# A change to a kernel

A Trainium2 kernel in Tile for eight cores. Each change is traced through the code before it is run; then its result is given, and at the end why.

## The inputs

From the reference program:

~~~python
D_MODEL = 1024
BATCH = 1
SEQ = 512
DEPTH = 2
CHUNK = 64
EPS = 1e-6
NEG_INF = -1e30
N_BRANCH = 3
BR_WIDTH = 512
SGU_BLOCK = 128
SGU_GROUPS = 8
SGU_GROUP_DIM = BR_WIDTH // SGU_GROUPS
MLA_HEADS = 8
MLA_NOPE = 64
MLA_ROPE = 32
MLA_V = 64
MLA_QK = MLA_NOPE + MLA_ROPE
MLA_Q_RANK = 256
MLA_KV_RANK = 128
ROPE_BASE = 10000.0
Q_BLOCK = 128
CA_HEADS = 8
CA_HEAD_DIM = BR_WIDTH // CA_HEADS
LEFT_CHUNKS = 8
BAND = (LEFT_CHUNKS + 1) * CHUNK
REL_CLIP = 128
IN_WIDTHS = (BR_WIDTH, BR_WIDTH, BR_WIDTH,
             MLA_Q_RANK, MLA_KV_RANK, MLA_ROPE, BR_WIDTH,
             BR_WIDTH, BR_WIDTH, BR_WIDTH, BR_WIDTH,
             N_BRANCH * D_MODEL)
D_IN = sum(IN_WIDTHS)
kernel_name = "hybrid_sgu_mla_chunkattn_streaming"
_drawn_inputs = setup_float32
def setup_float32(seed: int = 0) -> dict:
    key = jax.random.key(0)
    ks = jax.random.split(key, 16)
    f32 = jnp.float32
    L, D = DEPTH, D_MODEL
    nrm = lambda k, shape, s: jax.random.normal(k, shape, f32) * s
    return {
        "x": jax.random.normal(ks[0], (BATCH, SEQ, D), f32),
        "w_in": nrm(ks[1], (L, D, D_IN), D ** -0.5),
        "pre_g": 1.0 + nrm(ks[2], (L, D), 0.1),
        "post_g": 1.0 + nrm(ks[3], (L, D), 0.1),
        "sgu_ln_g": 1.0 + nrm(ks[4], (L, BR_WIDTH), 0.1),
        "sgu_ln_b": nrm(ks[5], (L, BR_WIDTH), 0.02),
        "sgu_w": nrm(ks[6], (L, SGU_GROUPS, SGU_BLOCK, SGU_BLOCK), SGU_BLOCK ** -0.5),
        "sgu_b": 1.0 + nrm(ks[7], (L, SGU_GROUPS, SGU_BLOCK), 0.1),
        "mla_q_norm_g": 1.0 + nrm(ks[8], (L, MLA_Q_RANK), 0.1),
        "mla_kv_norm_g": 1.0 + nrm(ks[9], (L, MLA_KV_RANK), 0.1),
        "mla_w_uq": nrm(ks[10], (L, MLA_Q_RANK, MLA_HEADS * MLA_QK), MLA_Q_RANK ** -0.5),
        "mla_w_ukv": nrm(ks[11], (L, MLA_KV_RANK, MLA_HEADS * (MLA_NOPE + MLA_V)), MLA_KV_RANK ** -0.5),
        "ca_rel_bias": nrm(ks[12], (L, CA_HEADS, 2 * REL_CLIP + 1), 0.5),
        "w_branch": nrm(ks[13], (L, N_BRANCH, BR_WIDTH, D), BR_WIDTH ** -0.5),
        "gate_b": nrm(ks[14], (L, N_BRANCH, D), 0.1),
        "w_out": nrm(ks[15], (L, D, D), D ** -0.5),
    }
def setup_float32(seed=0):
    import zlib
    import numpy as np
    out = dict(_drawn_inputs(seed))
    spreads = {}
    factors = {'sgu_ln_b': 4.672, 'mla_q_norm_g': 4.733, 'mla_kv_norm_g': 2.946}
    for name, (base, spread) in spreads.items():
        noise = np.random.default_rng([zlib.crc32(name.encode()), seed]).standard_normal(out[name].shape)
        drawn = base * np.exp(spread * noise) if base else spread * noise
        out[name] = __import__('jax').numpy.asarray(drawn.astype(out[name].dtype))
    for name, factor in factors.items():
        out[name] = (out[name] * factor).astype(out[name].dtype)
    return out
def setup_inputs():
    return {k: jnp.asarray(v).astype(jnp.bfloat16) for k, v in setup_float32(0).items()}
~~~

## The kernel

This version passes the check below. Parts that the changes do not touch are left out, as marked.

~~~python
import numpy as np
import concourse.bass as bass
from concourse.replica_groups import CoreAddress, get_dma_mask_from_physical, logical_to_physical_core_id
from concourse import mybir
BF = mybir.dt.bfloat16
F32 = mybir.dt.float32
H16 = mybir.dt.float16
AF = mybir.ActivationFunctionType
ALU = mybir.AluOpType
AX = mybir.AxisListType
W = ("core_a", "core_b", "hbm")
G = [list(range(8))]
EPS = 1e-6
DEPTH = 4
L = 2
OFF = dict(u=0, v=512, za=1024, lat=1536, zb=1952, q=2464, k=2976, vc=3488, zc=4000, g=4512)
def input_shard_spec():
    return {
        "x": (None, W, None),
        "sgu_w": (None, W, None, None),
        "sgu_b": (None, W, None),
        "sgu_ln_g": (None, W),
        "sgu_ln_b": (None, W),
        "mla_w_uq": (None, None, W),
        "mla_w_ukv": (None, None, W),
        "ca_rel_bias": (None, W, None),
    }
# ... lines 28 to 32 left out
    mask = np.zeros((128, 128), np.float32)
# ... lines 34 to 42 left out
def kernel(tc, ins, outs):
# ... lines 44 to 51 left out
    pool_e = nc.gpsimd
    pe = nc.tensor
    import contextlib
    with contextlib.ExitStack() as st:
        st.enter_context(nc.allow_non_contiguous_dma(reason="small strided parameter loads"))
        P = st.enter_context(tc.sbuf_pool(name="persist", bufs=1))
        Wk = st.enter_context(tc.sbuf_pool(name="work", bufs=2))
        W3 = st.enter_context(tc.sbuf_pool(name="work3", bufs=3))
        W1 = st.enter_context(tc.sbuf_pool(name="work1", bufs=1))
# ... lines 61 to 64 left out
        ps_o = st.enter_context(tc.psum_pool(name="ps_o", bufs=1))
        st.enter_context(tc.manual_schedule(engines={mybir.EngineType.PE, mybir.EngineType.DVE, mybir.EngineType.Activation, mybir.EngineType.Pool, mybir.EngineType.SP}))
        def T(shape, dt, name):
            return P.tile(shape, dt, name=name)
        def big(name, dt=F32, shape=(128, 512)):
            return ps_big.tile(list(shape), dt, name=name, tag="big")
# ... lines 71 to 75 left out
        pair = T([128, 128], F32, "pair")
        for h, q in enumerate((sp, act)):
            q.dma_start(out=x0[h * 64:(h + 1) * 64, :], in_=ins["x"][0, :, h * 512:(h + 1) * 512])
        pool_e.dma_start(out=cb[:], in_=cb_d[:, :])
        pool_e.dma_start(out=pgr[:], in_=ins["pre_g"].rearrange("l (k p) -> (l k) p", p=128))
        pgo = T([2 * L, 512], BF, "pgo")
        wlat = {l: T([128, 8, 416], BF, f"wlat{l}") for l in range(L)}
        act.dma_start(out=wlat[0][:, 0:2, :], in_=ins["w_in"][0, 0:256, OFF["lat"]:OFF["lat"] + 416].rearrange("(k p) c -> p k c", p=128))
        scr = nc.dram_tensor("relx", [L, 512], BF)
        rel = ins["ca_rel_bias"]
        pool_e.dma_start(out=scr[:, 0:257], in_=rel[:, 0, :])
        pool_e.dma_start(out=scr[:, 257:384].unsqueeze(2), in_=rel[:, 0, 256:257].unsqueeze(2).to_broadcast((L, 127, 1)))
        warm_act = T([128, 1], F32, "warm_act")
        def act_table(fn):
            act.activation(warm_act[:], wz[:, 0:1], fn)
        act_table(AF.Sqrt)
        ident, anti, mask = cb[:, 0:128], cb[:, 128:256], cb[:, 256:384]
        half = T([128, 128], BF, "half")
        dve.memset(half[:], 512.0)
        qTc = T([128, 512], H16, "qTc")
        kTc = T([128, 512], H16, "kTc")
        vc = T([128, 4, 128], H16, "vc")
        vm = T([128, 4, 128], H16, "vm")
        vh = T([128, 4, 128], BF, "vh")
        lnb_a = T([128, L, 128], BF, "lnb")
        far = T([128, 512], H16, "far")
        for t in (qTc[64:128, :], kTc[64:128, :], vc[:, :, 64:128], vm[:, :, 64:128], vh[:, :, 64:128], lnb_a[:, :, 64:128]):
            dve.memset(t, 0.0)
        for a, b in ((0, 64), (64, 0)):
            dve.tensor_tensor(pair[:, a:a + 64], ident[:, a:a + 64], ident[:, b:b + 64], op=ALU.add)
        dve.tensor_scalar(pair[:], pair[:], 1.0 / 1024, None, op0=ALU.mult)
        mhalf = T([128, 8], F32, "mhalf")
        dve.memset(mhalf[:], -0.5)
# ... lines 109 to 113 left out
        def warm(t, n, cols=512):
            for _ in range(n):
                pe.matmul(t[:, 0:cols], wz[:], wz[:].unsqueeze(1).to_broadcast((128, cols // 128, 128)), start=True, stop=True)
        lat0 = ps_o.tile([128, 512], F32, name="lat", tag="o")
        warm(lat0, 6)
        preg = T([128, L, 8], BF, "preg")
        sel = T([2 * L, L, 128], BF, "sel")
        ident16 = T([128, 128], H16, "ident16")
        w = ins["w_in"]
        whead, wg, wbr, wout = {}, {}, {}, {}
        par = {}
        chain = []
        hold = []
        hold_dve = []
        def ld(out, in_):
            x = sp.dma_start(out=out, in_=in_)
            while hold:
                tc.add_manual_dep(x.ins, hold.pop().ins.name, mybir.DependencyInfo(mybir.DependencyClass.Sync, mybir.DependencyReason.DATA), reason="weights behind an exchange")
            if len(chain) >= DEPTH:
                tc.add_manual_dep(x.ins, chain[-DEPTH].ins.name, mybir.DependencyInfo(mybir.DependencyClass.Sync, mybir.DependencyReason.DATA), reason="weight queue depth")
            chain.append(x)
            return x
        def load_lat(l, k0=0, k1=8):
            src = w[l, :, OFF["lat"]:OFF["lat"] + 416].rearrange("(k p) c -> p k c", p=128)
            for k in range(k0, k1, 2):
                ld(wlat[l][:, k:k + 2, :], src[:, k:k + 2, :])
        def load_head(l, names):
            if l not in whead:
                whead[l] = W1.tile([128, 8, 512], BF, name=f"whead{l}", tag=f"whead{l}")
            for nm in names:
                i = ["q", "k", "u", "za", "zb", "zc", "v", "vc"].index(nm)
                ld(whead[l][:, :, i * 64:(i + 1) * 64],
                   w[l, :, bass.ds(pid * 64 + OFF[nm], 64)].rearrange("(k p) c -> p k c", p=128))
        def load_gate(l):
            wg[l] = T([128, 8, 384], BF, f"wg{l}")
            for k in (0, 2, 4, 6):
                ld(wg[l][:, k:k + 2, :], w[l, k * 128:(k + 2) * 128, bass.ds(pid * 384 + OFF["g"], 384)].rearrange("(k p) c -> p k c", p=128))
        def load_br(l, n, a=0, b=4):
            if a == 0:
                wbr[l, n] = T([128, 4, 1024], BF, f"wbr{l}_{n}")
            src = ins["w_branch"][l, n].rearrange("(R i1 i0) d -> i1 R i0 d", R=8, i1=4)
            for i1 in range(a, b):
                ld(wbr[l, n][:, i1, :], src[i1])
        def load_out(l, p0, p1):
            if p0 == 0:
                wout[l] = W1.tile([128, 2, 8, 2, 256], BF, name="wout")
            for p in range(p0, p1):
                c, k, h = p % 4 // 2, 4 * (p // 4), p % 2
                n = h * 512 + c * 256
                ld(wout[l][:, c, k:k + 4, h, :], ins["w_out"][l, k * 128:(k + 4) * 128, n:n + 256].rearrange("(k p) n -> p k n", p=128))
        def sm(name, shape, src, dt=BF):
            t = T(shape, dt, name)
            sp.dma_start(out=t[:], in_=src)
            return t
# ... lines 168 to 173 left out
        for i in range(L):
            sp.dma_start(out=rows[6 + 3 * i:9 + 3 * i, :], in_=ins["gate_b"].rearrange("l n d -> l (n d)")[i, bass.ds(pid * 384, 384)].rearrange("(m p) -> m p", p=128))
        def load_rows():
            act.dma_start(out=rc_a[64:68, :], in_=rel[:, 0, 256:257].rearrange("l o -> o l").to_broadcast((4, L)))
            act.dma_start(out=rows[0:4, :], in_=ins["mla_q_norm_g"].rearrange("l (k p) -> (l k) p", p=128))
            act.dma_start(out=rows[4:6, :], in_=ins["mla_kv_norm_g"][:, :])
            act.dma_start(out=pgo[:], in_=ins["post_g"].rearrange("l (h c) -> (l h) c", h=2))
        load_head(0, ["vc", "v"])
        cols_a = T([128, 12], F32, "cols_a")
# ... lines 183 to 187 left out
        sgb_a = T([64, L, 128], BF, "sgb")
        lng_a = T([64, L], BF, "lng")
        pg_a = T([128, L, 512], BF, "postg")
        def load_hank(l):
            sp.dma_start(out=H_a[:, l, :, :], in_=bass.AP(tensor=scr[:, :].tensor, offset=1 + 512 * l, ap=[[1, 128], [128, 2], [1, 128]]))
        def load_up(l):
            sp.dma_start(out=wuq_a[:, l, :, 0:96], in_=ins["mla_w_uq"][l].rearrange("(k p) c -> p k c", p=128))
            sp.dma_start(out=wukv_a[:, l, :], in_=ins["mla_w_ukv"][l])
        def load_ws(l):
            sp.dma_start(out=ws_a[:, l, :], in_=ins["sgu_w"][l, 0])
        def spread_post(l):
            pp = ps_pt.tile([128, 512], F32, name="pp", tag="pt")
            pe.matmul(pp[:], sel[:, l], pgo[:], start=True, stop=True)
            act.copy(pg_a[:, l, :], pp[:])
        def load_after(l):
            if l == 0:
                load_hank(0)
                load_lat(0, 2, 8)
                load_head(0, ["u", "za"])
                load_head(0, ["zb", "zc"])
                load_gate(0)
                load_up(0)
                sp.dma_start(out=chcs[64:128, :], in_=ch_d[:, :])
                load_ws(0)
            elif l == 2:
                load_br(0, 0)
                sp.dma_start(out=lnb_a[:, :, 0:64], in_=ins["sgu_ln_b"][:, :].unsqueeze(0).to_broadcast((128, L, 64)))
                sp.dma_start(out=sgb_a[:], in_=ins["sgu_b"].rearrange("l o t -> o l t").to_broadcast((64, L, 128)))
                sp.dma_start(out=lng_a[:], in_=ins["sgu_ln_g"].rearrange("l c -> c l"))
                load_br(0, 2)
                load_br(0, 1)
                load_out(0, 0, 1)
            elif l == 1:
                load_lat(1, 6, 8)
                load_head(1, ["u", "za"])
                load_up(1)
                load_head(1, ["zb", "zc"])
                load_gate(1)
                load_br(1, 0, 0, 1)
            else:
                load_br(1, 0, 1, 4)
                load_br(1, 2)
                load_br(1, 1)
                load_out(1, 0, 1)
        def prep(l):
            d = par[l]
            pt = ps_pt.tile([128, 512], BF, name="pt_ws", tag="pt")
            pe.transpose(pt[:, 0:128], ws_a[:, l], ident)
            wsT = T([128, 128], BF, f"wsT{l}")
            d["wsT"] = wsT
            dve.tensor_copy(wsT[:], pt[:, 0:128])
            pool_e.affine_select(out=wsT[:], in_=wsT[:], pattern=[[1, 128]], compare_op=ALU.is_ge, fill=0.0, base=0, channel_multiplier=-1)
            lngf = T([64, 1], F32, f"lngf{l}")
            pool_e.tensor_copy(lngf[:], lng_a[:, l:l + 1])
            d["lng"] = lngf
        def prep_g(l):
            d = par[l]
            gbh = T([128, 3], F32, f"gbh{l}")
            d["gbh"] = gbh
            pool_e.tensor_scalar(gbh[:], cols_a[:, 6 + 3 * l:9 + 3 * l], 0.5, None, op0=ALU.mult)
        def prep_up(l):
            d = par[l]
            wuq = wuq_a[:, l]
            pool_e.tensor_copy(wuq[:, :, 96:112], wuq[:, :, 80:96])
            pool_e.tensor_copy(wuq[:, :, 112:128], wuq[:, :, 64:80])
            d["wuq"], d["wukv"] = wuq, wukv_a[:, l]
        def prep2(l):
            d = par[l]
            pw = ps_pt.tile([128, 512], F32, name="pw", tag="pt")
            pe.matmul(pw[:, 0:128], lnb_a[:, l], d["wsT"][:], start=True, stop=True)
            B2 = T([64, 128], F32, f"B2{l}")
            dve.tensor_tensor(B2[:], pw[0:64, 0:128], sgb_a[:, l], op=ALU.add)
            d["B2"] = B2
        def prep_lat(l):
            lg = T([128, 4], F32, f"lg{l}")
            pool_e.memset(lg[:], 1.0)
            pool_e.tensor_copy(lg[:, 0:1], cols_a[:, 2 * l:2 * l + 1])
            pool_e.tensor_copy(lg[:, 2:3], cols_a[:, 2 * l + 1:2 * l + 2])
            pool_e.tensor_copy(lg[:, 1:2], cols_a[:, 4 + l:5 + l])
            return lg
        def prep_bias(l):
            pb = ps_pt.tile([128, 512], F32, name="pb_rel", tag="pt")
            for i in range(2):
                pe.matmul(pb[:, i * 128:(i + 1) * 128], H_a[:, l, 1 - i, :], anti, start=True, stop=True)
            bias = T([128, 256], BF, f"bias{l}")
            if l == 0:
                act.copy(bias[:, 0:128], pb[:, 0:128])
                hold_dve.append(lambda: dve.tensor_tensor(bias[:, 128:256], pb[:, 128:256], mask, op=ALU.add))
            else:
                act.copy(bias[:], pb[:, 0:256])
                pool_e.tensor_tensor(bias[:, 128:256], bias[:, 128:256], mask, op=ALU.add)
            return bias
        def far_rows(l, eng):
            rcf = T([128, 1], F32, f"rcf{l}")
            eng.tensor_copy(rcf[64:68], rc_a[64:68, l:l + 1])
            eng.tensor_scalar(kTc[64:68, :], far[64:68, :], rcf[64:68], None, op0=ALU.mult)
        def block_rows():
            for t in (qTc, far):
                pool_e.memset(t[64:68, :], 1.0)
            pool_e.affine_select(out=qTc[64:68, :], in_=qTc[64:68, :], pattern=[[1, 512]], compare_op=ALU.is_ge, fill=0.0, base=0, channel_multiplier=-128)
            pool_e.affine_select(out=qTc[64:68, :], in_=qTc[64:68, :], pattern=[[-1, 512]], compare_op=ALU.is_ge, fill=0.0, base=127, channel_multiplier=128)
            pool_e.affine_select(out=far[64:68, :], in_=far[64:68, :], pattern=[[-1, 512]], compare_op=ALU.is_ge, fill=0.0, base=-129, channel_multiplier=128)
        def rms_first(a, name):
            tot = ps_s.tile([128, 512], F32, name=f"tot_{name}", tag="s")
            pe.matmul(tot[:, 0:1], pair[:], a, start=True, stop=False)
            return tot
        def rms_small(ss_ap, name, tot):
            pe.matmul(tot[:, 0:1], pair[:], ss_ap[1], start=False, stop=True)
            a = Wk.tile([128, 1], F32, name="rms_a")
            act.activation(a[:], tot[:, 0:1], AF.Sqrt, bias=epst[:])
            r = Wk.tile([128, 1], F32, name="rms_r")
            x = dve.reciprocal(r[:], a[:])
            return r, x
        class Fill:
            def __init__(self):
                self.q = []
            def add(self, fn):
                self.q.append(fn)
            def __call__(self, n):
                for _ in range(min(n, len(self.q))):
                    self.q.pop(0)()
        lgs, biases, fins = {}, {}, []
        def layer_body(l, x_h, x_b, lat, xq):
            H = H16
            xr = [W1.tile([128, 2, 8, 64], BF, name=f"xr{h}", tag=f"xr{h}") for h in range(4)]
            xs = W1.tile([128, 8, 512], H, name="xs", tag="xs")
            xrep = T([128, 8, 64], BF, f"xrep{l}")
            latT = T([128, 3, 8, 64], H, f"latT{l}")
            kT = W1.tile([128, 512], H, name="kT")
# ... lines 317 to 321 left out
            with tc.collective(replica_groups=G, shared_outs=outs_, sems=13) as cc:
                sems = list(cc.sems)
                def send(pairs, **kw):
                    s = sems.pop(0)
                    m = 0
                    for (dst, src), pat in pairs:
                        m += cc.remote_dma_broadcast_einops(dst, src, remote_sem=s, **pat)
                    return lambda: cc.wait_inc(s, m, acquire=[dst for (dst, _), _ in pairs])
                return layer_in(l, x_h, x_b, lat, xq, send, xr, xs, xrep, latT, kT, krr, vsr, gr, yr)
        def layer_in(l, x_h, x_b, lat, xq, send, xr, xs, xrep, latT, kT, krr, vsr, gr, yr):
            H = H16
            KS = (0, 4, 1, 5, 2, 6, 3, 7)
            def raw(k):
                return xr[k % 4][:, k // 4].rearrange("p R t -> p (R t)")
            xT = [T([128, 2, 64], BF, f"xT{l}_{j}") for j in range(4)]
            pT, got = {}, []
            def turn(j):
                if xq is not None:
                    xq(j * 128, (j + 1) * 128)
                pT[j] = ps_pt.tile([128, 128], BF, name="pT_x", tag="pt")
                pe.transpose(pT[j][:], x_b[:, j * 128:(j + 1) * 128], ident)
            def cols(j):
                dve.tensor_tensor(xT[j][:], pT[j][:].rearrange("p (h t) -> p h t", h=2),
                                  preg[:, l, :].rearrange("p (h j) -> p j h", h=2)[:, j].unsqueeze(2).to_broadcast((128, 2, 64)), op=ALU.mult)
                got.append(send([((xr[j][:], xT[j][:]), dict(repeat="R p k t -> S p k R t"))]))
            junk = W1.tile([128, 512], BF, name="junk")
            ss = []
            def square(c):
                ss.append(Wk.tile([128, 1], F32, name=f"ss{c}"))
                act.activation(junk[:, c * 256:(c + 1) * 256], x_b[:, c * 256:(c + 1) * 256], AF.Square, accum_out=ss[c][:])
# ... lines 352 to 354 left out
            if l == 0:
                pg_ps = ps_s.tile([128, 512], F32, name="pg_ps", tag="s")
# ... lines 357 to 382 left out
            pv = ps_pv.tile([128, 4, 128], F32, name="pv", tag="pv")
            def qk(i0, i1):
                for i in range(i0, i1):
                    k = KS[i]
                    pe.matmul(pqk[:], whead[l][:, k, 0:128], raw(k), start=(i == 0), stop=(i == 7))
            def vv(i0, i1):
                for i in range(i0, i1):
                    k = KS[i]
                    for b in range(4):
                        pe.matmul(pv[:, b, :], raw(k)[:, b * 128:(b + 1) * 128], whead[l][:, k, 384:512], start=(i == 0 and b == 0), stop=(i == 7 and b == 3))
# ... lines 393 to 399 left out
            dgr = Wk.tile([128, 64], BF, name="dgr")
# ... lines 401 to 403 left out
            prp = ps_s.tile([128, 512], F32, name="prp", tag="s")
# ... lines 405 to 412 left out
            xn = W1.tile([128, 512], H, name="xn")
            dve.tensor_scalar(xn[:], x_h[:], r[:], None, op0=ALU.mult)
            w2 = send([((xrep[:], rown[:]), dict(repeat="R p t -> S p R t"))])
            w2()
            act_table(AF.Exp)
            if l == 0:
                block_rows()
            xrf = xrep[:].rearrange("p R t -> p (R t)")
            def scale(k, eng=dve):
                eng.tensor_tensor(xs[:, k, :], raw(k), xrf, op=ALU.mult)
            xTn = W1.tile([128, 8, 64], H, name="xTn")
            def own_cols():
                pTn = ps_pt.tile([128, 4, 128], H, name="pT_xn", tag="pt")
                for j in range(4):
                    pe.transpose(pTn[:, j, :], xn[:, j * 128:(j + 1) * 128], ident16[:])
                for h in range(2):
                    dve.tensor_tensor(xTn[:, h * 4:(h + 1) * 4, :], pTn[:, :, h * 64:(h + 1) * 64],
                                      preg[:, l, h * 4:(h + 1) * 4].unsqueeze(2).to_broadcast((128, 4, 64)), op=ALU.mult)
            lc = {}
            def lat_mm():
                for k in range(8):
                    pe.matmul(lat[0:64, 0:256], xTn[:, k, :], wlat[l][:, k, 0:256], start=(k == 0), stop=(k == 7))
                    pe.matmul(lat[64:128, 0:160], xTn[:, k, :], wlat[l][:, k, 256:416], start=(k == 0), stop=(k == 7))
            def lat_sq():
                ssl = lc["s"] = Wk.tile([128, 1], F32, name="ssl")
                act.activation(junk[0:64, 0:256], lat[0:64, 0:256], AF.Square, accum_out=ssl[0:64])
                act.activation(junk[64:128, 0:128], lat[64:128, 0:128], AF.Square, accum_out=ssl[64:128])
            def lat_r():
                al = Wk.tile([128, 1], F32, name="al")
                dve.tensor_scalar(al[:], lc["s"][:], invn[:], EPS, op0=ALU.mult, op1=ALU.add)
                rl = lc["r"] = Wk.tile([128, 1], F32, name="rl")
                pool_e.tensor_tensor(rl[:], al[:], mhalf[:, 0:1], op=ALU.pow)
            def lat_rope():
                latn = lc["n"] = T([128, 256], H, f"latn{l}")
                pool_e.memset(latn[64:128, 192:256], 0.0)
                t1 = Wk.tile([128, 32], F32, name="t1")
                t2 = Wk.tile([128, 32], F32, name="t2")
                dve.tensor_tensor(t1[64:128, :], lat[64:128, 128:160], tokcs[64:128, 0:32], op=ALU.mult)
                dve.tensor_tensor(t2[64:128, 0:16], lat[64:128, 144:160], tokcs[64:128, 32:48], op=ALU.mult)
                dve.tensor_tensor(t2[64:128, 16:32], lat[64:128, 128:144], tokcs[64:128, 48:64], op=ALU.mult)
                for e in range(2):
                    dve.tensor_tensor(latn[64:128, 128 + 32 * e:160 + 32 * e], t1[64:128, :], t2[64:128, :], op=ALU.add)
            def lat_2():
                latn, rl = lc["n"], lc["r"]
                act.activation(latn[0:64, :], lat[0:64, 0:256], AF.Copy, scale=rl[0:64])
                act.activation(latn[64:128, 0:128], lat[64:128, 0:128], AF.Copy, scale=rl[64:128])
            def lat_3():
                lt = T([128, 4, 64], H, f"lt{l}")
                pL = ps_pt.tile([128, 4, 64], H, name="pL", tag="pt")
                for j in range(2):
                    pe.transpose(pL[:, 2 * j:2 * j + 2, :], lc["n"][:, j * 128:(j + 1) * 128], ident16[:])
                x = dve.tensor_tensor(lt[:], pL[:], lgs[l][:].unsqueeze(2).to_broadcast((128, 4, 64)), op=ALU.mult)
                wl = send([((latT[:], lt[:, 0:3, :]), dict(repeat="R p j t -> S p j R t")),
                           ((krr[64:128, :], lt[0:64, 3, :]), dict(repeat="R p t -> S p (R t)"))])
                wl()
                hold.append(x)
                load_after(l + 2)
            if l == 0:
                qk(0, 4)
                own_cols()
                qk(4, 8)
                vv(0, 8)
            else:
                vv(2, 4)
                qk(4, 6)
                own_cols()
                vv(4, 6)
                qk(6, 8)
                vv(6, 8)
            for k in KS[6:]:
                scale(k, pool_e)
            if l > 0:
                lat_mm()
                lat_sq()
            rc = ps_s.tile([128, 512], F32, name="rc", tag="s")
            for b in range(4):
                pe.matmul(rc[:, b:b + 1], xrf[:, b * 128:(b + 1) * 128], ident[:, 0:1], start=True, stop=True)
            if l == 0:
                par[0] = {"postg": pg_a[:, 0]}
                pcl = ps_pt.tile([128, 512], F32, name="pcl", tag="pt")
                pe.matmul(pcl[:, 0:12], rows[:], ident[0:12, 0:12], start=True, stop=True)
                biases[0] = prep_bias(0)
            for k in KS[:2]:
                scale(k)
            dve.scalar_tensor_tensor(qTc[0:64, :], pqk[0:64, :], 0.125, xrf[0:64, :], op0=ALU.mult, op1=ALU.mult)
            if l == 0:
                far_rows(0, dve)
            dve.tensor_tensor(kTc[0:64, :], pqk[64:128, :], xrf[64:128, :], op=ALU.mult)
            if l == 0:
                hold_dve.pop()()
            scale(KS[2])
            scale(KS[5], pool_e)
            rcs = Wk.tile([128, 4], F32, name="rcs")
            dve.tensor_copy(rcs[:], rc[:, 0:4])
            if l == 0:
                dve.tensor_copy(cols_a[:], pcl[:, 0:12])
                lgs[0] = prep_lat(0)
            vsb = W1.tile([128, 4, 64], F32, name="vsb")
            vst = T([128, 8], F32, f"vst{l}")
            fill = Fill()
            late = []
            def group(name, wt, c0, done, last=False):
                t = {}
                def one(i, k):
                    if i == 0:
                        t["t"] = big(name)
                    pe.matmul(t["t"][:], wt[:, k, c0:c0 + 128], xs[:, k, :], start=(i == 0), stop=(i == 7))
                    if i == 7:
                        late.append(lambda: done(t["t"])) if last else done(t["t"])
                for i, k in enumerate(KS[0:4] + KS[6:8] + KS[4:6]):
                    fill.add(lambda i=i, k=k: one(i, k))
            th = W1.tile([128, 512], H, name="th", tag="th")
            sza = W1.tile([64, 512], BF, name="sza")
            us = W1.tile([64, 512], BF, name="us")
            def done_uz(t):
                act.activation(th[64:128, :], t[64:128, :], AF.Tanh, scale=0.5)
                act.mul(us[:], t[0:64, :], 0.25)
                late.insert(0, lambda: done_uz2(t))
            def done_uz2(t):
                dve.scalar_tensor_tensor(sza[:], th[64:128, :], 1.0, t[64:128, :], op0=ALU.add, op1=ALU.mult)
                pool_e.tensor_tensor(us[:], us[:], sza[:], op=ALU.mult)
            th2 = W1.tile([128, 512], H, name="th2", tag="th2")
            sz = W1.tile([128, 512], BF, name="sz")
            def done_zz(t):
                act.activation(th2[:], t[:], AF.Tanh, scale=0.5)
                late.insert(0, lambda: done_zz2(t))
            def done_zz2(t):
                dve.scalar_tensor_tensor(sz[:], th2[:], 1.0, t[:], op0=ALU.add, op1=ALU.mult)
            gt = W1.tile([128, 3, 512], H, name="gt")
            def done_g(m):
                def f(t):
                    x = act.activation(gt[:, m, :], t[:], AF.Tanh, scale=0.5, bias=d["gbh"][:, m:m + 1])
                    send([((gr[:, :, m, :], gt[:, m, :]), dict(rearrange="R p (S t) -> S p R t"))])()
                return f
# ... lines 547 to 552 left out
            def S(i):
                b = blk[i]
                n = (b + 1) * 128
                s = ps_s.tile([128, 512], F32, name="s", tag="s")
                q_, k_ = (qTc, kTc) if i < 4 else (ctx["qTm"], kT)
                pe.matmul(s[:, 0:n], q_[:, b * 128:(b + 1) * 128], k_[:, 0:n], start=True, stop=False)
                if i < 4:
                    m = min(n, 256)
                    pe.matmul(s[:, n - m:n], ident, biases[l][:, 256 - m:256], start=False, stop=True)
                else:
                    pe.matmul(s[:, b * 128:n], ident, mask, start=False, stop=True)
                nm = Wk.tile([128, 1], F32, name="nm")
                dve.tensor_reduce(nm[:], s[:, 0:n], axis=AX.X, op=ALU.max, negate=True)
                ctx[i] = (s, n, nm)
            def E(i):
                s, n, nm = ctx[i]
                p = W3.tile([128, 512], H, name="p")
                rs = W3.tile([128, 1], F32, name="rs")
                act.activation(p[:, 0:n], s[:, 0:n], AF.Exp, bias=nm[:], scale=1.0, accum_out=rs[:])
                ctx[i] = [p, rs]
            def D(i):
                p, rs = ctx[i]
                rr = Wk.tile([128, 1], F32, name="rr")
                dve.reciprocal(rr[:], rs[:])
                dg = W3.tile([128, 128], H, name="dg")
                dve.tensor_scalar(dg[:], ident, rr[:], None, op0=ALU.mult)
                ctx[i].append(dg)
            def PT(i):
                b = blk[i]
                n = (b + 1) * 128
                p, rs, dg = ctx[i]
                pt = ps_pt.tile([128, 512], F32, name="pt", tag="pt")
                for j in range(b + 1):
                    pe.matmul(pt[:, j * 128:(j + 1) * 128], p[:, j * 128:(j + 1) * 128], dg[:], start=True, stop=True)
                pT = Wk.tile([128, 512], H, name="pT")
                act.copy(pT[:, 0:n], pt[:, 0:n])
                ctx[i] = pT
            def PV(i):
                b = blk[i]
                if i % 4 == 0:
                    ctx["o"] = ps_o.tile([128, 512], F32, name="o", tag="o")
                if i == 6:
                    ctx["o2"] = ps_pv.tile([128, 512], F32, name="o2", tag="pv")
                o, pT = ctx["o2" if i >= 6 else "o"], ctx[i]
                V = vc if i < 4 else vm
                for j in range(b + 1):
                    pe.matmul(o[:, b * 128:(b + 1) * 128], V[:, j, :], pT[:, j * 128:(j + 1) * 128], start=(j == 0), stop=(j == b))
            def up_q():
                pq = ps_pv.tile([128, 512], F32, name="pq", tag="pv")
                for k, slot in ((0, 0), (1, 2)):
                    pe.matmul(pq[:], d["wuq"][:, k, :], latT[:, slot], start=(k == 0), stop=(k == 1))
                pk = ps_o.tile([128, 512], F32, name="pk", tag="o")
                pe.matmul(pk[:], d["wukv"], latT[:, 1], start=True, stop=True)
                ctx["up"] = pq, pk
            def up_q2():
                pq, pk = ctx["up"]
                qTm = ctx["qTm"] = W1.tile([128, 512], H, name="qTm")
                act.mul(qTm[0:64, :], pq[0:64, :], 96 ** -0.5)
                act.copy(kT[0:64, :], pk[0:64, :])
                dve.tensor_tensor(qTm[64:128, :], pq[64:128, :], chcs[64:128, :], op=ALU.mult)
                pool_e.tensor_copy(kT[64:128, :], krr[64:128, :])
            def up_v():
                pvm = ps_pv.tile([128, 4, 128], F32, name="pvm", tag="pv")
                for b in range(4):
                    pe.matmul(pvm[:, b, 0:64], latT[:, 1, 2 * b:2 * b + 2, :], d["wukv"][:, 64:128], start=True, stop=True)
                act.copy(vm[:, :, 0:64], pvm[:, :, 0:64])
            def send_y(n, y):
                send([((yr[n][:], y[:]), dict(rearrange="R (i1 i0) (S t) -> S (R i0) i1 t", sizes=dict(i1=4)))])()
            def stats():
                vsq = W1.tile([128, 4, 64], F32, name="vsq", tag="vsq")
                dve.tensor_tensor(vsq[:], vsb[:], vsb[:], op=ALU.mult)
                dve.reduce_sum(vst[:, 4:8], vsq[:], axis=AX.X)
                send([((vsr[:], vst[:]), dict(repeat="R p c -> S p R c"))])()
            def sgu1():
                vs = Wk.tile([128, 8], F32, name="vs")
                dve.reduce_sum(vs[:], vsr[:].rearrange("p R c -> p c R"), axis=AX.X)
                mv = Wk.tile([128, 8], F32, name="mv")
                pool_e.tensor_scalar(mv[:], vs[:], 1.0 / 512, None, op0=ALU.mult)
                m2 = Wk.tile([128, 4], F32, name="m2")
                pool_e.tensor_tensor(m2[:], mv[:, 0:4], mv[:, 0:4], op=ALU.mult)
                va = Wk.tile([128, 4], F32, name="va")
                pool_e.tensor_tensor(va[:], mv[:, 4:8], m2[:], op=ALU.subtract)
                pool_e.tensor_scalar(va[:], va[:], 0.0, EPS, op0=ALU.max, op1=ALU.add)
                vr = Wk.tile([128, 4], F32, name="vr")
                pool_e.tensor_tensor(vr[:], va[:], mhalf[:, 0:4], op=ALU.pow)
                vx = W1.tile([128, 4, 64], F32, name="vx", tag="vsq")
                pool_e.tensor_tensor(vx[:], vsb[:], mv[:, 0:4].unsqueeze(2).to_broadcast((128, 4, 64)), op=ALU.subtract)
                pool_e.tensor_tensor(vh[:, :, 0:64], vx[:], vr[:].unsqueeze(2).to_broadcast((128, 4, 64)), op=ALU.mult)
            def sgu3():
                pm = ps_pv.tile([128, 4, 128], F32, name="pm", tag="pv")
                for b in range(4):
                    pe.matmul(pm[:, b, :], vh[:, b, :], d["wsT"][:], start=True, stop=True)
                ya1 = W1.tile([64, 4, 128], BF, name="ya1", tag="ya1")
                dve.scalar_tensor_tensor(ya1[:], pm[0:64], d["lng"][:], d["B2"][:].unsqueeze(1).to_broadcast((64, 4, 128)), op0=ALU.mult, op1=ALU.add)
                y_a = T([64, 512], BF, f"y_a{l}")
                hold.append(dve.tensor_tensor(y_a[:], ya1[:].rearrange("p b t -> p (b t)"), us[:], op=ALU.mult))
                send_y(0, y_a)
                load_out(l, 1, 3)
# ... lines 651 to 653 left out
            def y_attn(n, half):
                y = T([64, 512], BF, f"y{n}_{l}")
                x = dve.scalar_tensor_tensor(y[:], ctx["o"][0:64, :], 0.25, sz[half * 64:(half + 1) * 64, :], op0=ALU.mult, op1=ALU.mult)
                send_y(n, y)
                hold.append(x)
                load_out(l, 3, 4)
            def y_mla(y, c):
                if y is None:
                    y = T([64, 512], BF, f"y1_{l}")
                o = ctx["o2" if c == 0 else "o"]
                x = dve.scalar_tensor_tensor(y[:, c:c + 256], o[0:64, c:c + 256], 0.25, sz[0:64, c:c + 256], op0=ALU.mult, op1=ALU.mult)
                if c == 0:
                    send_y(1, y)
                    hold.append(x)
                return y
            pbs = {}
            def branch(n):
                def one(dt):
                    if dt == 0:
                        pbs[n] = big("pb", shape=(128, 8, 64))
                    t = pbs[n]
                    if n == 2 and dt >= 4:
                        if dt == 4:
                            pbs["h"] = ps_pv.tile([128, 8, 64], F32, name="pbh", tag="pv")
                        t = pbs["h"]
                    for i1 in range(4):
                        pe.matmul(t[:, dt, :], wbr[l, n][:, i1, dt * 128:(dt + 1) * 128], yr[n][:, i1, :], start=(i1 == 0), stop=(i1 == 3))
                for dt in range(8):
                    fill.add(lambda dt=dt: one(dt))
            grf = gr[:].rearrange("p R m t -> p (R m t)")
            mn = {}
            def merge(n, m):
                if n not in mn:
                    mn[n] = W1.tile([128, 512], BF, name=f"mn{n}", tag="th2" if n == 0 else "th")
                c0 = (m - 8 * n) % 3
                dve.scalar_tensor_tensor(mn[n][:].rearrange("p (c t) -> p c t", c=8)[:, c0::3, :],
                                         gr[:].rearrange("p R m t -> p (R m) t")[:, n * 8 + c0:n * 8 + 8:3, :], 1.0,
                                         pbs[n][:, c0::3, :], op0=ALU.add, op1=ALU.mult)
            branch(0)
            branch(2)
            for i in range(8):
                S(i)
                if i == 3:
                    up_q()
                    late.pop(0)()
                    up_q2()
                    late.pop(0)()
                if i == 1:
                    lat_2()
                E(i)
                if i == 0:
                    if l == 0:
                        lat_mm()
                        lat_sq()
                    scale(KS[3])
                    lat_r()
                    lat_rope()
                    scale(KS[4])
                    d = par[l]
                else:
                    D(i - 1)
                if i == 7:
                    late.pop(0)()
                    y_attn(2, 1)
                if i == 1:
                    dve.tensor_tensor(vc[:, :, 0:64], pv[:, :, 64:128], rcs[:].unsqueeze(2).to_broadcast((128, 4, 64)), op=ALU.mult)
                    for b in range(4):
                        act.activation(vsb[:, b, :], pv[:, b, 0:64], AF.Copy, scale=rcs[:, b:b + 1], accum_out=vst[:, b:b + 1])
                    fill(3 if l else 8)
                    lat_3()
                    fill(1)
                    prep_up(l)
                    late.pop(0)()
                elif i != 3 and l + i > 0:
                    fill(3)
                if i == 3:
                    if l == 0:
                        prep(0)
                    sgu1()
                    fill(3)
                if i >= 2:
                    PT(i - 2)
                if i == 2:
                    late.pop(0)()
                    stats()
                    prep_g(l)
                if i == 4:
                    up_v()
                if l + i > 0:
                    fill(2 if i < 7 else 1)
                if i >= 3:
                    PV(i - 3)
# ... lines 746 to 748 left out
                if i == 6 and l == L - 1:
                    fin = W1.tile([128, 2, 8, 256], BF, name="fin", tag="whead0")
                    pool_e.memset(fin[:].rearrange("p a b c -> p (a b c)").bitcast(F32), 0.0)
                    fins.append(fin)
            D(7)
            PT(6)
            PT(7)
            late.pop()()
            PV(5)
            y1 = y_mla(None, 256)
            fill(2)
            PV(6)
            PV(7)
            y_mla(y1, 0)
            fill(len(fill.q) - 8)
            merge(0, 0)
            merge(0, 1)
            load_out(l, 4, 8)
            if l + 1 < L:
                load_head(l + 1, ["q", "k", "vc", "v"])
                load_lat(l + 1, 0, 4)
                par[l + 1] = {"postg": pg_a[:, l + 1]}
                lgs[l + 1] = prep_lat(l + 1)
                prep(l + 1)
                biases[l + 1] = prep_bias(l + 1)
            fill(100)
            act_table(AF.Sqrt)
            merge(0, 2)
            mn[2] = W1.tile([128, 512], BF, name="mn2", tag="th")
            def merge_half(h):
                c = slice(h * 256, (h + 1) * 256)
                dve.scalar_tensor_tensor(mn[2][:, c], grf[:, 1024 + h * 256:1280 + h * 256], 1.0, pbs["h" if h else 2][:].rearrange("p a b -> p (a b)")[:, c], op0=ALU.add, op1=ALU.mult)
            m01 = W1.tile([128, 512], BF, name="m01", tag="ya1")
            for h in range(2):
                merge_half(h)
            dve.tensor_tensor(m01[:], mn[0][:], mn[2][:], op=ALU.add)
            po = [ps_pv.tile([128, 512], F32, name="po", tag="pv"), ps_pt.tile([128, 512], F32, name="po1", tag="pt")]
            mT, mn1 = [], []
            pb1 = [ps_s.tile([128, 4, 64], F32, name="pb1", tag="s") for _ in range(2)]
            for h in range(2):
                for dt in range(4):
                    for i1 in range(4):
                        c = (4 * h + dt) * 128
                        pe.matmul(pb1[h][:, dt, :], wbr[l, 1][:, i1, c:c + 128], yr[1][:, i1, :], start=(i1 == 0), stop=(i1 == 3))
            spread_post(l)
            for h in range(2):
                c = slice(h * 256, (h + 1) * 256)
                mn1.append(W1.tile([128, 256], BF, name=f"mn1{h}"))
                dve.scalar_tensor_tensor(mn1[h][:], grf[:, 512 + h * 256:512 + (h + 1) * 256], 1.0, pb1[h][:].rearrange("p a b -> p (a b)"), op0=ALU.add, op1=ALU.mult)
                m = T([128, 4, 64], BF, f"mT{l}_{h}")
                dve.tensor_tensor(m[:].rearrange("p a b -> p (a b)"), m01[:, c], mn1[h][:], op=ALU.add)
                mT.append(m)
            junk2 = W1.tile([128, 512], BF, name="junk")
            tg = W1.tile([128, 512], F32, name="tg")
            so = []
            lat = None
            for k0 in (0, 4):
                for c in range(2):
# ... lines 807 to 809 left out
            for c in range(2):
                cs = slice(c * 256, (c + 1) * 256)
                so.append(Wk.tile([128, 1], F32, name=f"so{c}"))
                act.activation(junk2[:, cs], po[c][:, 0:256], AF.Square, accum_out=so[c][:])
                if c == 0:
                    dve.tensor_tensor(tg[:, cs], po[c][:, 0:256], d["postg"][:, cs], op=ALU.mult)
            tot = rms_first(so[0][:], f"o{l}")
            if l + 1 < L:
                lat = ps_o.tile([128, 512], F32, name="lat", tag="o")
                warm(lat, 1)
            if l + 1 < L:
                far_rows(l + 1, pool_e)
            dve.tensor_tensor(tg[:, 256:512], po[1][:, 0:256], d["postg"][:, 256:512], op=ALU.mult)
            r, _ = rms_small([x[:] for x in so], f"o{l}", tot)
            if lat is not None:
                warm(lat, 4)
            xb = T([128, 512], BF, f"xb{l}")
            def xb_cols(c0, c1):
                dve.scalar_tensor_tensor(xb[:, c0:c1], tg[:, c0:c1], r[:], x_h[:, c0:c1], op0=ALU.mult, op1=ALU.add)
            if l + 1 == L:
                xb_cols(0, 256)
                xb_cols(256, 512)
                return None, xb, lat, None
            def make_xf():
                xf = W1.tile([128, 512], F32, name="xf")
                dve.scalar_tensor_tensor(xf[:], tg[:], r[:], x_h[:], op0=ALU.mult, op1=ALU.add)
                return xf
            return make_xf, xb, lat, xb_cols
        xc, xb, lat, xq = x0, x0, lat0, None
        for l in range(L):
            xc, xb, lat, xq = layer_body(l, xc, xb, lat, xq)
# ... lines 841 to 844 left out
        with tc.collective(replica_groups=G, shared_outs=[fin[:]], sems=2) as cc:
            sems = list(cc.sems)
            for arm in tc.SwitchCoreId([mybir.EngineType.Pool], n=512):
                rank = arm.logical % 8
                base = arm.logical - rank
                phys = [logical_to_physical_core_id(base + q, arm.node_id_4) for q in range(8)]
                to = CoreAddress.from_physical(phys[0])
                masks = [get_dma_mask_from_physical(p, phys[0]) for p in phys]
                if rank == 0:
                    cc.wait_entry_barrier(synchronizes=[fin[:]])
                for h in range(2):
                    if rank:
                        cc.remote_dma(fin[:, h, rank, :], xb[:, h * 256:(h + 1) * 256], remote_sem=sems[h], pid=to.pnc, routing_id=arm.pa.rid, dma_engine_mask=masks[rank])
                    else:
                        cc.wait_inc(sems[h], sum(bin(m).count("1") for m in masks[1:]), acquire=[fin[:, h]])
        for c in range(2):
# ... lines 861 to 863 left out
~~~

## The check

Each version is built for the chip and then run in the instruction-level simulator with its race detector on. The run must end, and the outputs must be finite and agree with the reference within bounds. A version can fail by a data race, a semaphore race, a deadlock, NaN or inf, wrong values, a read of memory that it has not written, or a refusal by the build. The simulator fills memory that was never written with NaN and refuses most reads of bytes that still belong to an earlier tile. Tile gives a tile its slot at its first write; tiles of one tag take their slots in the order in which the code first writes them, while other ready work may be reordered; a deadlock over slots is found when the kernel is built. The race detector takes semaphore waits and drains, with what follows from them, as order. Queue order serves between TensorE's matmuls and transposes, except in the row-tile case below; on another engine it does not order a compute instruction's write after an earlier compute instruction's read, whatever the distance. It also counts as data races, when nothing orders them, two engines on one PSUM bank and 32-partition quadrant, reads included; two matmuls from different row tiles of one tiling mode into one bank and quadrant; and two Pool instructions in which different Q7 cores both read or both write the same 16 partitions, the cores being counted from each operand's start partition. A wait on an engine's compute instruction covers its earlier compute instructions. Most reads of SBUF or PSUM bytes last written under another tensor's name are refused, padding included.

## Change 1, to the kernel above

~~~diff
--- before.py
+++ after.py
@@ -125,12 +125,14 @@
         chain = []
         hold = []
         hold_dve = []
+        hold_pool = []
+        depth = [DEPTH + 1]
         def ld(out, in_):
             x = sp.dma_start(out=out, in_=in_)
             while hold:
                 tc.add_manual_dep(x.ins, hold.pop().ins.name, mybir.DependencyInfo(mybir.DependencyClass.Sync, mybir.DependencyReason.DATA), reason="weights behind an exchange")
-            if len(chain) >= DEPTH:
-                tc.add_manual_dep(x.ins, chain[-DEPTH].ins.name, mybir.DependencyInfo(mybir.DependencyClass.Sync, mybir.DependencyReason.DATA), reason="weight queue depth")
+            if len(chain) >= depth[0]:
+                tc.add_manual_dep(x.ins, chain[-depth[0]].ins.name, mybir.DependencyInfo(mybir.DependencyClass.Sync, mybir.DependencyReason.DATA), reason="weight queue depth")
             chain.append(x)
             return x
         def load_lat(l, k0=0, k1=8):
@@ -210,6 +212,7 @@
                 sp.dma_start(out=chcs[64:128, :], in_=ch_d[:, :])
                 load_ws(0)
             elif l == 2:
+                depth[0] = DEPTH
                 load_br(0, 0)
                 sp.dma_start(out=lnb_a[:, :, 0:64], in_=ins["sgu_ln_b"][:, :].unsqueeze(0).to_broadcast((128, L, 64)))
                 sp.dma_start(out=sgb_a[:], in_=ins["sgu_b"].rearrange("l o t -> o l t").to_broadcast((64, L, 128)))
@@ -236,10 +239,15 @@
             wsT = T([128, 128], BF, f"wsT{l}")
             d["wsT"] = wsT
             dve.tensor_copy(wsT[:], pt[:, 0:128])
-            pool_e.affine_select(out=wsT[:], in_=wsT[:], pattern=[[1, 128]], compare_op=ALU.is_ge, fill=0.0, base=0, channel_multiplier=-1)
             lngf = T([64, 1], F32, f"lngf{l}")
-            pool_e.tensor_copy(lngf[:], lng_a[:, l:l + 1])
             d["lng"] = lngf
+            def on_pool():
+                pool_e.affine_select(out=wsT[:], in_=wsT[:], pattern=[[1, 128]], compare_op=ALU.is_ge, fill=0.0, base=0, channel_multiplier=-1)
+                pool_e.tensor_copy(lngf[:], lng_a[:, l:l + 1])
+            if l == 0:
+                on_pool()
+            else:
+                hold_pool.append(on_pool)
         def prep_g(l):
             d = par[l]
             gbh = T([128, 3], F32, f"gbh{l}")
@@ -275,7 +283,7 @@
                 hold_dve.append(lambda: dve.tensor_tensor(bias[:, 128:256], pb[:, 128:256], mask, op=ALU.add))
             else:
                 act.copy(bias[:], pb[:, 0:256])
-                pool_e.tensor_tensor(bias[:, 128:256], bias[:, 128:256], mask, op=ALU.add)
+                hold_pool.append(lambda: pool_e.tensor_tensor(bias[:, 128:256], bias[:, 128:256], mask, op=ALU.add))
             return bias
         def far_rows(l, eng):
             rcf = T([128, 1], F32, f"rcf{l}")
@@ -471,7 +479,10 @@
                 qk(0, 4)
                 own_cols()
                 qk(4, 8)
-                vv(0, 8)
+                vv(0, 2)
+                biases[0] = prep_bias(0)
+                hold_dve.pop()()
+                vv(2, 8)
             else:
                 vv(2, 4)
                 qk(4, 6)
@@ -491,16 +502,15 @@
                 par[0] = {"postg": pg_a[:, 0]}
                 pcl = ps_pt.tile([128, 512], F32, name="pcl", tag="pt")
                 pe.matmul(pcl[:, 0:12], rows[:], ident[0:12, 0:12], start=True, stop=True)
-                biases[0] = prep_bias(0)
-            for k in KS[:2]:
-                scale(k)
+            else:
+                for k in KS[:2]:
+                    scale(k)
             dve.scalar_tensor_tensor(qTc[0:64, :], pqk[0:64, :], 0.125, xrf[0:64, :], op0=ALU.mult, op1=ALU.mult)
+            dve.tensor_tensor(kTc[0:64, :], pqk[64:128, :], xrf[64:128, :], op=ALU.mult)
             if l == 0:
                 far_rows(0, dve)
-            dve.tensor_tensor(kTc[0:64, :], pqk[64:128, :], xrf[64:128, :], op=ALU.mult)
-            if l == 0:
-                hold_dve.pop()()
-            scale(KS[2])
+            else:
+                scale(KS[2])
             scale(KS[5], pool_e)
             rcs = Wk.tile([128, 4], F32, name="rcs")
             dve.tensor_copy(rcs[:], rc[:, 0:4])
@@ -705,6 +715,8 @@
                     if l == 0:
                         lat_mm()
                         lat_sq()
+                        for k in KS[:3]:
+                            scale(k)
                     scale(KS[3])
                     lat_r()
                     lat_rope()
@@ -775,13 +787,13 @@
             act_table(AF.Sqrt)
             merge(0, 2)
             mn[2] = W1.tile([128, 512], BF, name="mn2", tag="th")
-            def merge_half(h):
-                c = slice(h * 256, (h + 1) * 256)
-                dve.scalar_tensor_tensor(mn[2][:, c], grf[:, 1024 + h * 256:1280 + h * 256], 1.0, pbs["h" if h else 2][:].rearrange("p a b -> p (a b)")[:, c], op0=ALU.add, op1=ALU.mult)
             m01 = W1.tile([128, 512], BF, name="m01", tag="ya1")
-            for h in range(2):
-                merge_half(h)
-            dve.tensor_tensor(m01[:], mn[0][:], mn[2][:], op=ALU.add)
+            hb = W1.tile([128, 256], BF, name="hb")
+            act.copy(hb[:], pbs["h"][:].rearrange("p a b -> p (a b)")[:, 256:512])
+            pool_e.scalar_tensor_tensor(mn[2][:, 256:512], grf[:, 1280:1536], 1.0, hb[:], op0=ALU.add, op1=ALU.mult)
+            pool_e.tensor_tensor(m01[:, 256:512], mn[0][:, 256:512], mn[2][:, 256:512], op=ALU.add)
+            dve.scalar_tensor_tensor(mn[2][:, 0:256], grf[:, 1024:1280], 1.0, pbs[2][:].rearrange("p a b -> p (a b)")[:, 0:256], op0=ALU.add, op1=ALU.mult)
+            dve.tensor_tensor(m01[:, 0:256], mn[0][:, 0:256], mn[2][:, 0:256], op=ALU.add)
             po = [ps_pv.tile([128, 512], F32, name="po", tag="pv"), ps_pt.tile([128, 512], F32, name="po1", tag="pt")]
             mT, mn1 = [], []
             pb1 = [ps_s.tile([128, 4, 64], F32, name="pb1", tag="s") for _ in range(2)]
@@ -819,6 +831,8 @@
                 warm(lat, 1)
             if l + 1 < L:
                 far_rows(l + 1, pool_e)
+                while hold_pool:
+                    hold_pool.pop()()
             dve.tensor_tensor(tg[:, 256:512], po[1][:, 0:256], d["postg"][:, 256:512], op=ALU.mult)
             r, _ = rms_small([x[:] for x in so], f"o{l}", tot)
             if lat is not None:
~~~

### Trace

1. The hunks in order.
 - `ld` uses `depth[0]`, which starts at 5; `hold_pool` is a new list.
 - `load_after(2)` sets `depth[0] = DEPTH`, which is 4.
 - `prep`: the Pool select on `wsT` and the copy into `lngf` become `on_pool`, deferred for l=1.
 - `prep_bias(1)`: the Pool mask add is deferred.
 - Layer 0: `prep_bias(0)` and its held DVE add move between `vv(0, 2)` and `vv(2, 8)` (tag "pt").
 - Layer 0: the `kTc[0:64]` write now precedes `far_rows`, and the scales of `KS[:3]` leave this place.
 - Layer 0, i==0: those three scales run after `lat_sq()`.
 - The n=2 merge is split by columns. DVE takes 0:256; ACT copies `pbs["h"]` into the new `hb` [128,256] BF; Pool forms 256:512 of `mn[2]` and `m01`.
 - After `far_rows(1, pool_e)`, `hold_pool` is emptied.

2. Depth. The first five `ld` calls find len(chain) = 0..4 and get no edge; the sixth gets `chain[-5]`, the first load. After the switch, a call takes `chain[-4]`. Every target is an earlier SP DMA, so no edge points forward. Does dropping an edge leave some reader uncovered? The edge only throttles: each weight tile's readers have their own dependency on its DMA, and Tile generates the semaphores. The throttle protects no bytes of `wlat`, `wg` and `wbr`, since they are separate tiles per layer.

3. `prep_bias(0)` moved up. It reads `H_a[:, 0]`, `anti` and `mask`. The caller of `load_after(0)`, which issues `load_hank(0)`, is in left-out lines. The span moved across (vv, Pool scales, `rc`, `pcl`) contains no such call, so the load still comes before the read. `par` is not used by this function. `hold_dve` receives one lambda and gives it up at once; the later pop is removed, and l=1 appends nothing.

4. Slots of "pt". The old order was pTn, pcl, pb_rel; the new one is pTn, pb_rel, pcl. Can PE wait here on something behind it? pb_rel needs earlier tiles released, and pTn is released by the two `xTn` ops, already on DVE. Then pcl needs at most pb_rel released, by the ACT copy and the held DVE add, which depend on the pb matmuls and on no later PE work. This is looser than before.

5. PE accumulation across the move. `pv` has start only at i==0, b==0 and stop at i==7, b==3. The two pb matmuls with start=True fall inside that group. Two live PSUM tiles never share a bank, and the Trainium skill's PSUM page confines a start's clearing of bits to the output's bank and quadrants. `pv` keeps its sums. ACT reading pb columns 0:128 and DVE reading 128:256 share a bank; Tile's bank tracking orders the pair.

6. `kTc`. The two writes are partitions 0:64 from `pqk` and 64:68 from `far`, so swapping them changes no value. `far` and the `qTc` rows come from `block_rows()`, earlier in the code. S(0) follows both writes.

7. The delayed scales. Does any matmul read `xs[:, KS[0..2]]` before it is written? The readers are `one(i, k)` through `fill`. At l=0, i=0 the conditions `l + i > 0` are false, so the first printed fill is `fill(8)` at i==1. The three scales are issued at i==0, then KS[3] and KS[4]; KS[5..7] ran on Pool before. All eight slices are written before the first trip. For l=1, the else branches still scale KS[0..2] before the loop. Lines 547–552 are unseen. `lat_mm` reads `xTn`, so the DVE wait in `lat_r` ends regardless of the scales.

8. Deferred Pool work for l=1. The closures capture each call's own `wsT`, `lngf`, `l` and `bias`. In layer 0 they are emptied after `far_rows`; the pop order is mask add, then `on_pool`. The printed readers of `wsT`, `lngf` and `biases[1]` are in layer 1's `prep2`, `sgu3` and `S`, so they are traced after the writes. The call of `prep2` is not printed. At l=0, `on_pool()` runs at once. `lngf1` is first written at the flush, before `sgu3` of layer 1. The deferred mask add touches `bias` and `mask` only, so pb_rel is released by `act.copy(bias[:], ...)`.

9. Could the flush race with `far_rows` on Pool? Its operands start at partition 64, while the next add starts at partition 0, so the core counts differ. The bytes are different tensors, though: `rcf`, `kTc`, `far` and `rc_a` against `bias` and `mask`. No common bytes are accessed, so there is no conflict over them. Inside `on_pool`, the `wsT` select and the `lngf` copy are likewise disjoint, and both start at partition 0.

10. Split merge, indices. `pbs["h"]` is filled for dt 4..7, 64 columns each, so flat 256:512 is exactly what `hb` copies. `pbs[2]` has dt 0..3 at 0:256. `grf` is 8·3·64 = 1536 wide; 1280:1536 and 1024:1280 match the old `merge_half`. `m01` gets both halves before the `mT` ops read them. `mn[0]` is complete, because `merge(0, 0..2)` covers column blocks c0::3 for c0 = 0, 1, 2.

11. Split merge, legality. GpSimd cannot touch PSUM; the Pool operands are `grf`, `hb`, `mn[0]`, `mn[2]` and `m01`, all SBUF, and `act.copy` makes the PSUM read. All operands start at partition 0 over 128 partitions, so each core stays on its own 16. Is `scalar_tensor_tensor` available on Pool? The Trainium skill does not say. The op is a scalar add and a two-input multiply, and Pool elsewhere runs `tensor_scalar` and `tensor_tensor` with mixed H16/BF types. This residue stays open.

12. Split merge, order and slots. `mn[2]` takes tag "th" after `th`'s DVE reader `done_uz2`; `m01` takes "ya1" after its reader, the `y_a` product. Both of those come earlier in the code. Pool waits on ACT's `hb` and on DVE's `merge(0, 2)`; ACT's copy waits on PE's branch only. DVE then waits on Pool at h=1 of `mT`. The chain PE→ACT→Pool→DVE has no return edge. `po` in "pv" may wait for `hb`, which needs only earlier PE work. Layer 1's `hb` write follows layer 0's Pool read by Tile's tracking, not by queue order.

13. Values and space. `hb` rounds half of one branch to BF, the precision already used for `mn[2]`. It adds 512 bytes per partition; the total cannot be formed from the printed part.

14. Weighing. No race, cycle or unwritten read emerged. The riskiest new access is Pool's read of `hb` for `mn[2][:, 256:512]`, closed by `act.copy(hb[:], ...)` and its tracked dependency. What remains is whether the build accepts the Pool instruction and the unseen space. A pass is expected.

Verdict before the run: it passes the check (chance of passing: 80 in 100).

### Result

The version was refused by the build.

~~~text
ValueError: I-857: Engine Pool is invalid for TensorScalarPtr instruction. Must be DVE. A scalar_tensor_tensor runs only on the Vector engine (DVE), and the compiler refuses the program. Use nc.vector.scalar_tensor_tensor
~~~

## Why change 1 failed

Another version passed the same check. Against the failing version:

~~~diff
--- before.py
+++ after.py
@@ -790,7 +790,9 @@
             m01 = W1.tile([128, 512], BF, name="m01", tag="ya1")
             hb = W1.tile([128, 256], BF, name="hb")
             act.copy(hb[:], pbs["h"][:].rearrange("p a b -> p (a b)")[:, 256:512])
-            pool_e.scalar_tensor_tensor(mn[2][:, 256:512], grf[:, 1280:1536], 1.0, hb[:], op0=ALU.add, op1=ALU.mult)
+            g1 = W1.tile([128, 256], BF, name="g1")
+            pool_e.tensor_scalar(g1[:], grf[:, 1280:1536], 1.0, None, op0=ALU.add)
+            pool_e.tensor_tensor(mn[2][:, 256:512], g1[:], hb[:], op=ALU.mult)
             pool_e.tensor_tensor(m01[:, 256:512], mn[0][:, 256:512], mn[2][:, 256:512], op=ALU.add)
             dve.scalar_tensor_tensor(mn[2][:, 0:256], grf[:, 1024:1280], 1.0, pbs[2][:].rearrange("p a b -> p (a b)")[:, 0:256], op0=ALU.add, op1=ALU.mult)
             dve.tensor_tensor(m01[:, 0:256], mn[0][:, 0:256], mn[2][:, 0:256], op=ALU.add)
~~~

The refused instruction is the line the change adds: `pool_e.scalar_tensor_tensor(mn[2][:, 256:512], grf[:, 1280:1536], 1.0, hb[:], op0=ALU.add, op1=ALU.mult)`. `pool_e` is `nc.gpsimd`. The message says that this call becomes a TensorScalarPtr instruction, that Pool is invalid for it, and that it "runs only on the Vector engine (DVE)". The rule therefore comes from the message. Nothing about shape, dtype, order or space enters: the choice of engine alone decides the case.

Before the change the same arithmetic stood in `merge_half`, issued as `dve.scalar_tensor_tensor`, the engine that the message names. Every other printed `scalar_tensor_tensor` is on `dve` too.

The repair adds `g1` and splits the operation: `pool_e.tensor_scalar(g1[:], grf[:, 1280:1536], 1.0, None, op0=ALU.add)`, then `pool_e.tensor_tensor(mn[2][:, 256:512], g1[:], hb[:], op=ALU.mult)`. Both forms are already used on Pool by the passing kernel, in `prep_g` and in `done_uz2`. The refused instruction is gone, so this is a cure. The sum is now rounded to BF in `g1` before the product, and the version passes with it.

On a chip. The build refuses this version, so no program exists and nothing reaches a chip.

The trace in hindsight. Step 11 went wrong. It asked "Is `scalar_tensor_tensor` available on Pool?", and then leaned on likeness: "Pool elsewhere runs `tensor_scalar` and `tensor_tensor`". That two simple forms run on Pool does not show that the fused form does. The step's "mixed H16/BF types" also holds only for `tensor_tensor`, in `scale`; no printed Pool `tensor_scalar` mixes the two. Step 14 named the doubt but still called `hb` the riskiest access and forecast a pass.

The printed code held a strong hint, though no proof. Each `scalar_tensor_tensor` outside the new line is on `dve`, in `qTc`, `done_uz2`, `done_zz2`, `sgu3`, `y_attn`, `y_mla`, `merge`, the `mn[2][:, 0:256]` line, the `mn1` line, `xb_cols` and `make_xf`. In `done_uz2` the next line gives a plain `tensor_tensor` to `pool_e`. The added line was thus the first of its kind on that engine in the printed code. The engine rule itself is one that a writer must know.

Step 9 speaks of differing core counts and closes on separate tensors; the build stopped before any run of this version, and the passing version keeps those lines.

To carry over. When a change moves an instruction from `dve` to `pool_e`, check that this very operation is legal on Pool: `scalar_tensor_tensor` is DVE only by the build's message, while `tensor_scalar` and `tensor_tensor` are accepted there in this kernel.
